# A change to a kernel

A Trainium2 kernel in raw Bass. Each change is traced through the code before it is run; then its result is given, and at the end why.

## The inputs

From the reference program:

~~~python
D_MODEL = 1024
BATCH = 1
SEQ = 512
DEPTH = 1
N_RET_HEADS = 8
RET_HEAD_DIM = D_MODEL // N_RET_HEADS
RET_WIDTH = N_RET_HEADS * RET_HEAD_DIM
RET_CHUNK = 128
ROPE_BASE = 10000.0
CONV_WIDTH = D_MODEL
CONV_GROUPS = 8
CONV_K = 3
FFN_HIDDEN = -(-8 * D_MODEL // (3 * 256)) * 256
EPS = 1e-6
N_MOD = 6
IN_SPLITS = [RET_WIDTH, RET_WIDTH, RET_WIDTH, RET_WIDTH,
             CONV_WIDTH, CONV_WIDTH, CONV_WIDTH,
             D_MODEL, D_MODEL]
IN_COLS = sum(IN_SPLITS)
N_DIFF_HEADS = 4
DIFF_HEAD_DIM = 64
DIFF_V_DIM = 2 * DIFF_HEAD_DIM
DIFF_WIDTH = N_DIFF_HEADS * DIFF_V_DIM
N_MLSTM_HEADS = 4
MLSTM_QK_DIM = 64
MLSTM_V_DIM = 128
MLSTM_WIDTH = N_MLSTM_HEADS * MLSTM_V_DIM
MIX_WIDTH = DIFF_WIDTH + MLSTM_WIDTH
CONV_WIDTH_2 = 4
CHUNK = 64
Q_BLOCK = 128
D_FF = 4 * D_MODEL
ROPE_THETA = 10000.0
IN_WIDTH = sum(IN_SIZES)
IN_OFFSETS = tuple(int(o) for o in np.cumsum(IN_SIZES)[:-1])
CONV_CH = 2 * N_MLSTM_HEADS * MLSTM_QK_DIM
_drawn_inputs = setup_inputs
def setup_inputs(seed=0):
    out = dict(first_inputs(seed))
    for name, value in second_inputs(seed + 1).items():
        if name != "x":
            out[name + "_2"] = value
    return out
def setup_inputs(seed=0):
    import zlib
    import numpy as np
    out = dict(_drawn_inputs(seed))
    spreads = {}
    factors = {'norm_mix_g': 8.0,
     'norm_ffn_g': 64.0,
     'conv_b_2': 8.0,
     'b_igate_2': 64.0,
     'lambda_k2_2': 6.128,
     'ret_w_out': 3.312}
    for name, (base, spread) in spreads.items():
        noise = np.random.default_rng([zlib.crc32(name.encode()), seed]).standard_normal(out[name].shape)
        drawn = base * np.exp(spread * noise) if base else spread * noise
        out[name] = __import__('jax').numpy.asarray(drawn.astype(out[name].dtype))
    for name, factor in factors.items():
        out[name] = (out[name] * factor).astype(out[name].dtype)
    return out
~~~

## The kernel

This version passes the check below. Parts that the changes do not touch are left out, as marked.

~~~python
from contextlib import ExitStack
import numpy as np
import concourse.bass as bass
from concourse import mybir
F32 = mybir.dt.float32
F32R = mybir.dt.float32r
ALU = mybir.AluOpType
ACT = mybir.ActivationFunctionType
AX = mybir.AxisListType
P = 128
D = 1024
S = 512
KC = D // P
NB = S // P
UC = 256
BUFS = 2
EPS = 1e-6
HEAD = 128
DQK = 64
BIG = 1e30
TRI = [512, 384, 256, 128]
TRI_AT = [0, 512, 896, 1152]
U_CONV = 0
U_COUT = 12
U_RET = 20
U_GA = 36
U_ROUT = 40
U_MIX = 44
U_FFN = 48
# ... lines 30 to 34 left out
U_MLP = 99
U_END = 131
X_H1, X_CV, X_RET, X_MRG, X_H2, X_HID, X_H3, X_O, X_H4, X_HID2 = 0, 4, 8, 12, 16, 20, 31, 35, 43, 47
C_ID, C_MS, C_MQ, C_COS2, C_SIN2, C_INVF = 0, 128, 256, 384, 896, 1408
C_ALL = C_INVF + 1
# ... lines 40 to 45 left out
Z_ALL = 9232
QAT = [0, 128, 384, 768]
LAMBDA_INIT = 0.2
def done(u):
    return u + 1 + BUFS
def free(u):
    return u + 1
class Steps:
    def __init__(self, eng, sem):
        self.eng, self.sem, self.n, self.at = eng, sem, 0, 0
    def link(self, ins):
        self.n += 1
        ins.then_inc(self.sem, 1)
        self.eng.wait_ge(self.sem, self.at + self.n)
    def loop(self, start, end, per):
        return _StepLoop(self, start, end, per)
class _StepLoop:
    def __init__(self, steps, start, end, per):
        self.s, self.start, self.end, self.per = steps, start, end, per
        self.ctx = ExitStack()
    def __enter__(self):
        i = self.ctx.enter_context(self.s.eng.Fori(self.start, self.end))
        self.was, self.n0 = self.s.at, self.s.n
        self.s.at = self.was + (i - self.start) * self.per if self.start else self.was + i * self.per
        return i
    def __exit__(self, *e):
        r = self.ctx.__exit__(*e)
        if e[0] is None:
            assert self.s.n - self.n0 == self.per, (self.s.n - self.n0, self.per)
            self.s.at = self.was
            self.s.n = self.n0 + self.per * (self.end - self.start)
        return r
def program(nc, t_in, out):
    ctx = ExitStack()
    with ctx:
        def sb(name, shape, dt=F32, c=ctx):
            return c.enter_context(nc.sbuf_tensor(name, shape, dt))
        X = sb("x_res", [P, KC, S])
# ... lines 84 to 87 left out
        ga_lo = sb("ga_lo", [P, KC, S], F32R)
        acc = sb("acc", [P, KC, S])
        con = sb("con", [P, C_ALL])
        col1 = sb("col1", [P, N1])
        col2 = sb("col2", [P, N2])
        cs = sb("cs", [P, KC])
        mod = sb("mod", [P, 48])
# ... lines 95 to 98 left out
        sqp = sb("sqp", [P, 2, S])
        rstd = sb("rstd", [P, S])
        tmp = sb("tmp", [P, 2, S])
        rope1 = sb("rope1", [P, 2, S])
        em2 = sb("em2", [P, S])
        pm_2 = sb("pm_2", [P, TRI[2]])
        Z = sb("work", [P, Z_ALL])
# ... lines 106 to 112 left out
        G = ctx.enter_context(nc.psum_tensor("gemm_ps", [P, 4, S], F32))
        T = ctx.enter_context(nc.psum_tensor("tail_ps", [P, 4, S], F32))
        sems = {}
        def sm(name):
            if name not in sems:
                sems[name] = ctx.enter_context(nc.semaphore(name))
            return sems[name]
        ident = con[:, C_ID:C_ID + P]
        mask_s, mask_q = con[:, C_MS:C_MS + P], con[:, C_MQ:C_MQ + P]
        cos2, sin2 = con[:, C_COS2:C_COS2 + S], con[:, C_SIN2:C_SIN2 + S]
        xin = acc[:, :, :].rearrange("p a b -> p (a b)").rearrange("p (b d) -> p b d", b=NB)
        prow1, prow2 = sqp[0:N1, 0, 0:P], par2[0:N2, 0:P]
        lam_row = small[0:1, 0:8]
        def zv(a, n, w):
            return Z[:, a:a + n * w].rearrange("p (n w) -> p n w", n=n)
        u_cv, cv = zv(0, 2, S), zv(2052, 2, S)
        u_pad = Z[:, 1024:1024 + 2 * 514].rearrange("p (n w) -> p n w", n=2)
        ada = zv(3076, 2, 2048)
        ada_sum = Z[:, 7172:7172 + 2048]
        FIRST_SLOTS = 6
        def ada_first(t):
            k = t % FIRST_SLOTS
            return att[:, 2048 * k:2048 * (k + 1)] if k < 4 else ada[:, k - 4]
        qq, kk, sw, gg = zv(0, 2, S), zv(1024, 2, S), zv(3072, 2, S), zv(4096, 2, S)
        vv = zv(2048, NB, UC)
        decay = zv(5120, 2, S)
        pp = [Z[:, 6144 + 1280 * h:6144 + 1280 * (h + 1)] for h in range(2)]
        v_mean = small[:, 8:16]
        pp_blocks = [[q[:, TRI_AT[b]:TRI_AT[b] + TRI[b]] for b in range(NB)] for q in pp]
        sga = zv(0, KC, S)
        xg = zv(4096, KC, S)
        gate = zv(0, 2, S)
        q2, k2 = zv(0, 4, S), zv(2048, 4, S)
        mqk = [zv(4096, 2, S), zv(5120, 2, S)]
        mo = zv(6144, 4, S)
        m_pad = Z[:, 8192:8192 + 2 * 515].rearrange("p (n w) -> p n w", n=2)
        vd, vm = [acc[:, 4 * i:4 * i + 4, :] for i in range(2)]
        out_tok = Z[:, 0:NB * D].rearrange("p (b d) -> p b d", b=NB)
        small_rope = sqp[:, 1]
        xr = acc
        pr = [[att[:, 1280 * (2 * k + c):1280 * (2 * k + c + 1)] for c in range(2)] for k in range(2)]
        pt, dsq, drs = att[:, 5120:6400], att[:, 6400:6400 + S], att[:, 6400 + S:6400 + 2 * S]
        sums = [small[:, 40:48], small[:, 8:16]]
        nmax = [small[:, 48:56], small[:, 16:24]]
        row_top = small[:, 56:60]
        r12_col = small[:, 60:64]
        pm = [rope1[:, 0], rope1[:, 1, 0:TRI[1]], pm_2[:, :], rope1[:, 1, TRI[1]:S]]
        nm, nmd = [Z[:, 8192 + S * k:8192 + S * (k + 1)] for k in range(2)]
        i_row, f_row, f_row2, lf_row, b_row, m_row, one_row, zero_row = [Z[0:4, S * k:S * (k + 1)] for k in range(8)]
        nm_row, bm_row = par2[0:4, 0:S], tmp[0:4, 1]
        gain12 = small[:, 24:32]
        a_col, nlam, dgain = small[:, 16:32], small[:, 34:35], small[:, 35:36]
        def sel(h):
            return ident[0:4, h:h + 1].to_broadcast([4, P])
        spare = Z[:, Z_ALL - 2 * S:Z_ALL].rearrange("p (n w) -> p n w", n=2)
        norm_tmp = [tmp[:, :, :], u_cv]
        sq_sum = [rope1[:, 0], rope1[:, 1]]
        POOL_SQ = {k: (1, k in (4, 16, 20, 24)) for k in (4, 5, 6, 16, 17, 18, 20, 21, 22, 24, 25, 26)}
        POOL_SQ.update({k: (k % 2, k < 10) for k in range(8, 14)})
        POOL_SQ = {k: POOL_SQ[k] for k in sorted(POOL_SQ)}
        def bc2(ap):
            return ap.unsqueeze(1).to_broadcast([P, 2, S])
        def ps(p):
            return G[:, 2 * p:2 * p + 2, :]
        def sq_buf(k):
            return sqp[:, :, :] if k % 2 == 0 else (u_cv if k < 4 else spare)
        def w(name):
            return t_in[name][0].rearrange("(t p) n -> p t n", p=P)
        S_BANK = [(0, 0), (1, 0), (2, 0), (1, 384)]
        Q_BANK = [(1, 384), (2, 0), (1, 0), (0, 0)]
        def turned(h, b):
            q, at = S_BANK[b]
            if h == 3:
                return T[:, q, at:at + TRI[b]]
            return (T[:, 3, 0:S], G[:, 3, 0:TRI[1]], T[:, 3, 0:TRI[2]], G[:, 3, TRI[1]:S])[b]
        def pv_bank(h):
            return G[:, 3] if h < 3 else T[:, 3]
        def var_bank(h):
            return T[:, 3] if h < 3 else T[:, 0]
        block = ctx.enter_context(nc.Block())
        @block.sync
        def _(sp):
            def at(n):
                return n if isinstance(n, int) else sp.snap(n)
            def load(u, p, src, kc=KC):
                sp.wait_ge(sm("lo_split"), free(u))
                sp.sem_inc(sm("loads"), 1)
                sp.dma_start(raw[:, p, 0:kc], src).then_inc(sm(f"raw_in{p}"), 16)
            def pair(name, n):
                return w(name)[:, :, bass.ds(at(n), UC)]
# ... lines 203 to 212 left out
            def load_ada_first(t):
                if t >= FIRST_SLOTS:
                    sp.wait_ge(sm("ada_used"), done(t - FIRST_SLOTS))
                sp.dma_start(ada_first(t), t_in["ada_w"][0][t * P:(t + 1) * P, 0:2048])\
                    .then_inc(sm(f"ada_first{t % FIRST_SLOTS}"), 16)
            def load_ada(a, p, third, t):
                src = t_in["ada_w"][0][bass.ds(at(t * P), P), third * 2048:(third + 1) * 2048]
                sp.wait_ge(sm("ada_used"), free(a))
                sp.sem_inc(sm("loads"), 1)
                sp.dma_start(ada[:, p], src).then_inc(sm(f"ada_in{p}"), 16)
# ... lines 223 to 240 left out
            with sp.Fori(0, 2) as i:
                for k in range(6):
                    if k < 5:
                        col = (6144, 5120, 4096)[(k + 1) % 3] + (k + 1) // 3 * UC
                        load(U_CONV + 6 * i + k + 1, (k + 1) % 2, pair("w_in", col + i * 2 * UC))
                    else:
                        load(U_CONV + 6 * i + 6, 0, pair("w_in", 6144 + 2 * UC + i * (8192 - 6144 - 2 * UC)))
                    if k < 4:
# ... lines 249 to 272 left out
            def ffn_loads(u, base, pairs, kc):
                with sp.Fori(0, pairs) as i:
                    load(u + 2 * i, 0, pair("ffn_w_gate", base * P + i * UC))
                    load(u + 2 * i + 1, 1, pair("ffn_w_up", base * P + i * UC))
                with sp.Fori(0, 2) as i:
                    for m in range(2):
                        src = t_in["ffn_w_down"][0][bass.ds(at(base * P), kc * P), bass.ds(at(i * 2 * UC + m * UC), UC)]
                        load(u + 2 * pairs + 2 * i + m, m, src.rearrange("(t p) n -> p t n", p=P), kc)
# ... lines 281 to 283 left out
            for k, kind in enumerate(IN2):
                u = U_IN2 + k
                if kind == "gates":
                    sp.wait_ge(sm("lo_split"), free(u))
                    src = w("w_in_2")[:, :, 3072:3080].rearrange("p t (g c) -> p t g c", g=2)
                    for g in range(2):
                        sp.dma_start(raw[:, u % 2, :, 32 * g:32 * g + 4], src[:, :, g, :])\
                            .then_inc(sm("gate_w_in" if g else f"raw_in{u % 2}"), 16)
                else:
                    load(u, u % 2, pair("w_in_2", IN2_COL[kind]))
            for m in range(4):
                load(U_OUT2 + m, (U_OUT2 + m) % 2, pair("w_out_2", m * UC))
            with sp.Fori(0, 4) as g:
                for m in range(8):
                    u = U_MLP + 8 * g + m
                    p = (U_MLP + m) % 2
                    if m < 4:
                        load(u, p, pair("w_up_2", g * D + m * UC))
                    else:
                        src = t_in["w_down_2"][0][bass.ds(at(g * D), D), (m - 4) * UC:(m - 3) * UC]
                        load(u, p, src.rearrange("(t p) n -> p t n", p=P))
# ... lines 305 to 311 left out
        def _(pool):
            TWO_PI = 2 * np.pi
            parts, rest = [], TWO_PI
            for k in range(3):
                q = 2.0 ** (np.floor(np.log2(rest)) - 7)
                parts.append(float(np.floor(rest / q) * q))
                rest -= parts[-1]
            parts.append(float(np.float32(rest)))
            ROUND = 1.5 * 2.0 ** 23
            step = Steps(pool, sm("pool_step"))
            step.link(pool.memset(u_pad[:, :, 0:2], 0.0))
            step.link(pool.memset(ones[:, :], 1.0))
            pool.sem_inc(sm("pads"), 1)
            pool.wait_ge(sm("rstd_ready"), 1)
            pool.wait_ge(sm("x_ready"), 8)
            for j in range(4):
                pool.tensor_tensor(xr[:, 2 * j:2 * j + 2], X[:, 2 * j:2 * j + 2], bc2(rstd[:, :]), ALU.mult)\
                    .then_inc(sm("xr_ready"), 1)
            ang, n, prod = rope1[:, 0], rope1[:, 1], small_rope
            pool.wait_ge(sm("pos_in"), 16)
            pool.wait_ge(sm("con_in"), 16)
            pool.wait_ge(sm("sq_used"), 4)
            step.link(pool.tensor_copy(ang, rope1[:, 1].bitcast(mybir.dt.int32)))
            step.link(pool.tensor_scalar(ang, ang, con[:, C_INVF:C_INVF + 1], None, ALU.mult))
            for turn in range(2):
                step.link(pool.tensor_scalar(n, ang, float(1 / TWO_PI), ROUND, ALU.mult, ALU.add))
                step.link(pool.tensor_scalar(n, n, -ROUND, None, ALU.add))
                for part in parts:
                    step.link(pool.tensor_scalar(prod, n, part, None, ALU.mult))
                    step.link(pool.tensor_tensor(ang, ang, prod, ALU.subtract))
            step.link(pool.tensor_scalar(n, ang, float(np.pi / 2), -TWO_PI, ALU.is_gt, ALU.mult))
            step.link(pool.tensor_tensor(n, n, ang, ALU.add))
            step.link(pool.tensor_scalar(n, n, float(np.pi / 2), 3.1415925, ALU.add, ALU.min))
            step.link(pool.tensor_scalar(n, n, -3.1415925, None, ALU.max))
            step.link(pool.tensor_scalar(ang, ang, 3.1415925, -3.1415925, ALU.min, ALU.max))
            pool.sem_inc(sm("angles"), 1)
            for k in POOL_SQ:
                if k == 16:
                    pool.wait_ge(sm("rstd_ready"), 3)
                    pool.wait_ge(sm("x_split"), X_H3 + 4)
                    for j in range(4):
                        xp = X[:, 2 * j:2 * j + 2]
                        step.link(pool.tensor_tensor(xp, xp, bc2(rope1[:, 0]), ALU.mult))
                        for c in (2 * j, 2 * j + 1):
                            ins = pool.tensor_scalar(X[:, c], X[:, c], col1[:, 64 + c:65 + c], None, ALU.mult)
                        ins.then_inc(sm("x_block1"), 1)
                        pool.wait_ge(sm("x_block1"), j + 1)
                pool.wait_ge(sm("sq_ready"), k + 1)
                s, (o, first) = sq_buf(k), POOL_SQ[k]
                if first:
                    pool.tensor_tensor(sq_sum[o], s[:, 0], s[:, 1], ALU.add).then_inc(sm("sq_used"), 1)
                else:
                    step.link(pool.tensor_tensor(sq_sum[o], sq_sum[o], s[:, 0], ALU.add))
                    pool.tensor_tensor(sq_sum[o], sq_sum[o], s[:, 1], ALU.add).then_inc(sm("sq_used"), 1)
                pool.wait_ge(sm("sq_used"), k + 1)
        @block.scalar
        def _(act):
            step = Steps(act, sm("act_step"))
            a = act.activation
            def hi(u, p):
                act.wait_ge(sm(f"raw_in{p}"), 8 * u - 8 * p + 16)
                act.wait_ge(sm("unit_done"), free(u))
                a(w_hi[:, p], raw[:, p], ACT.Copy).then_inc(sm("hi_split"), 1)
            def split_hi(dst, src, scale=1.0):
                return a(dst, src, ACT.Copy, scale=scale).then_inc(sm("x_hi"), 1)
            def rms(n_sq, bank, dst=rstd, width=D, ready="rstd_ready"):
                act.wait_ge(sm("sq_used"), n_sq)
                step.link(a(dst[:, :], T[:, bank], ACT.Ln, scale=1.0 / width, bias=EPS))
                a(dst[:, :], dst[:, :], ACT.Exp, scale=-0.5).then_inc(sm(ready), 1)
            def squares(k, src):
                if k >= 2:
                    act.wait_ge(sm("sq_used"), k - 1)
                a(sq_buf(k), src, ACT.Square).then_inc(sm("sq_ready"), 1)
# ... lines 385 to 429 left out
            with step.loop(0, 4, 1) as i:
                u = U_RET + 4 * i
                for m in range(2):
# ... lines 433 to 435 left out
                    if m == 0:
                        act.wait_ge(sm("evac"), free(u) + 1)
                    else:
                        act.wait_ge(sm("rotated"), 2 * i + 1)
                    a(sw[64:128], G[0:64, 2 * m:2 * m + 2], ACT.Copy)
# ... lines 441 to 478 left out
            def ffn_up(u, pairs, xb):
                with act.Fori(0, pairs) as i:
                    hi(u + 2 * i + 1, 1)
                    act.wait_ge(sm("unit_done"), done(u + 2 * i))
                    act.wait_ge(sm("evac"), free(u + 2 * i) + 1)
                    a(gate, ps(0), ACT.Silu).then_inc(sm("gate_ready"), 1)
                    hi(u + 2 * i + 2, 0)
                    act.wait_ge(sm("evac"), done(u + 2 * i + 1))
                    split_hi(ga_hi[:, bass.ds(2 * i, 2), :], tmp[:, :, :])
# ... lines 488 to 514 left out
            step.link(a(rstd[:, :], rstd[:, :], ACT.Ln, scale=1.0 / D, bias=EPS))
            a(rstd[:, :], rstd[:, :], ACT.Exp, scale=-0.5).then_inc(sm("rstd2_ready"), 1)
            act.wait_ge(sm("lam_dots"), 1)
            a(lam_row[:, 2:4], lam_row[:, 0:2], ACT.Exp).then_inc(sm("lam_exp"), 1)
# ... lines 519 to 534 left out
            for k in range(5):
# ... lines 536 to 545 left out
                if k in (0, 1):
                    act.wait_ge(sm("evac"), done(u))
                    i = k
                    for n in range(2):
                        ins = a(mqk[i][:, n], m_pad[:, n, 0:S], ACT.Identity,
                                scale=col2[:, 32 + 2 * i + n:33 + 2 * i + n], bias=col2[:, 48 + 2 * i + n:49 + 2 * i + n])
                    ins.then_inc(sm("mconv0"), 1)
                if k in (1, 2):
# ... lines 554 to 557 left out
            for h in range(4):
# ... lines 559 to 582 left out
                split_hi(ga_hi[:, 4 + h], tmp[:, 0])
            def softmax_exp(h, c):
                bank = T if c == 0 else G
                act.wait_ge(sm("nmax"), 2 * h + c + 1)
                for b in range(NB):
                    wd = P * (b + 1)
                    q, at = Q_BANK[b]
                    k = slice(4 * c + b, 4 * c + b + 1)
                    ins = a(pr[h % 2][c][:, QAT[b]:QAT[b] + wd], bank[:, q, at:at + wd], ACT.Exp, scale=DQK ** -0.5,
                            bias=nmax[h % 2][:, k], accum_out=sums[h % 2][:, k])
                ins.then_inc(sm("p_ready"), 1)
            def turned_copy(h, blocks):
                for b in blocks:
                    ins = a(pt[:, TRI_AT[b]:TRI_AT[b] + TRI[b]], turned(h, b), ACT.Copy)
                ins.then_inc(sm("pt_ready"), 1)
            hi(U_OUT2 + 1, (U_OUT2 + 1) % 2)
            softmax_exp(0, 0)
            softmax_exp(0, 1)
            for h in range(4):
                act.wait_ge(sm("p_turned"), 2 * h + 1)
                turned_copy(h, (0, 1, 3))
                if h == 0:
                    softmax_exp(1, 0)
                act.wait_ge(sm("p_turned"), 2 * h + 2)
                turned_copy(h, (2,))
                if 1 <= h < 3:
                    softmax_exp(h + 1, 0)
                if h < 3:
                    softmax_exp(h + 1, 1)
                act.wait_ge(sm("dpv_done"), h + 1)
                a(dsq, pv_bank(h), ACT.Square).then_inc(sm("dsq_ready"), 1)
                act.wait_ge(sm("dvar_done"), h + 1)
                step.link(a(drs, var_bank(h), ACT.Ln, scale=1.0 / HEAD, bias=EPS))
                a(drs, drs, ACT.Exp, scale=-0.5).then_inc(sm("d_rstd"), 1)
                act.wait_ge(sm("d_out"), h + 1)
                split_hi(ga_hi[:, h], tmp[:, h % 2], scale=dgain[:, 0:1])
            for j in range(4):
                u = U_OUT2 + j
                if j < 3:
                    hi(u + 2, u % 2)
                act.wait_ge(sm("evac"), done(u))
                squares(16 + j, acc[:, 2 * j:2 * j + 2])
            rms(20, 0)
            for j in range(4):
                act.wait_ge(sm("x_new"), j + 1)
                for n in range(2):
                    c = 2 * j + n
                    ins = a(h2_hi[:, c], X[:, c], ACT.Copy, scale=col2[:, 16 + c:17 + c])
                ins.then_inc(sm("x_hi"), 1)
                squares(20 + j, X[:, 2 * j:2 * j + 2])
            def mlp_up(u):
                for m in range(4):
                    p = (U_MLP + m) % 2
                    hi(u + m + 1, 1 - p)
                    if isinstance(u, int) and u == U_MLP and m == 0:
                        rms(24, 1)
                    act.wait_ge(sm("evac"), done(u + m))
                    a(ga_hi[:, 2 * m:2 * m + 2], tmp[:, :, :], ACT.Square).then_inc(sm("x_hi"), 1)
            def mlp(u):
                mlp_up(u)
                for m in range(4):
                    hi(u + 5 + m, (U_MLP + m + 1) % 2)
# ... lines 645 to 648 left out
            for j in range(4):
# ... lines 650 to 652 left out
                act.wait_ge(sm("evac"), done(u))
                squares(24 + j, acc[:, 2 * j:2 * j + 2])
            rms(28, 0)
            for j in range(4):
# ... lines 657 to 661 left out
        def _(dve):
# ... lines 663 to 666 left out
            def lo(u, p):
                dve.wait_ge(sm("hi_split"), u + 1)
                tt(w_lo[:, p], raw[:, p], w_hi[:, p].bitcast(F32), ALU.subtract).then_inc(sm("lo_split"), 1)
            def evacuated(u):
                dve.wait_ge(sm("evac"), done(u - 1))
                dve.sem_inc(sm("evac"), 1)
            def split_lo(k, dst, src, hi_part):
                dve.wait_ge(sm("x_hi"), k + 1)
                tt(dst, src, hi_part.bitcast(F32), ALU.subtract).then_inc(sm("x_split"), 1)
                dve.wait_ge(sm("x_split"), k + 1)
            def ada_add(a, p, t):
                dve.wait_ge(sm(f"ada_in{p}"), 8 * (a - KC) - 8 * p + 16)
                stt(ada_sum, ada[:, p], cs[:, bass.ds(t, 1)], ada_sum, ALU.mult, ALU.add).then_inc(sm("ada_used"), 1)
                dve.wait_ge(sm("ada_used"), done(a))
            def ada_cols(third):
                dve.wait_ge(sm("mod_done"), third)
                step.link(tt(mod[:, 16 * third:16 * third + 16], T[:, 0, 0:16],
                             col1[:, 16 * third:16 * third + 16], ALU.add))
# ... lines 685 to 692 left out
            dve.wait_ge(sm("turned2"), 1)
            cp(col2[:, :], T[:, 2, 0:N2]).then_inc(sm("col2_ready"), 1)
            dve.wait_ge(sm("col2_ready"), 1)
            tt(gain12, col1[:, 64:72], col2[:, 0:8], ALU.mult).then_inc(sm("gain12_ready"), 1)
            dve.wait_ge(sm("gain12_ready"), 1)
            dve.wait_ge(sm("xr_ready"), 4)
# ... lines 699 to 752 left out
            with dve.Fori(0, 4) as i:
# ... lines 754 to 760 left out
                dve.wait_ge(sm("unit_done"), done(u + 1))
                tt(acc[:, bass.ds(2 * i, 2), :], ps(1), tmp[:, :, :], ALU.mult).then_inc(sm("evac"), 1)
            ada_cols(2)
            step.link(stt(gs[:, 8:16], mod[:, 32:40], 1.0, col1[:, 56:64], ALU.add, ALU.mult))
            dve.wait_ge(sm("rope_ready"), 1)
            lo(U_RET + 1, 1)
            with step.loop(0, 4, 5) as i:
                u = U_RET + 4 * i
                for m, dst in ((0, qq), (1, kk)):
                    if m == 1:
                        lo(u + 2, 0)
                    dve.wait_ge(sm("swapped"), 2 * i + m + 1)
                    tt(dst, ps(m), bc2(rope1[:, 0]), ALU.mult).then_inc(sm("evac"), 1)
                    step.link(tt(sw, sw, bc2(rope1[:, 1]), ALU.mult))
                    dve.wait_ge(sm("evac"), done(u + m))
                    tt(dst, dst, sw, ALU.add).then_inc(sm("rotated"), 1)
                lo(u + 3, 1)
                def decayed(h):
                    dve.wait_ge(sm("scores"), 2 * i + h + 1)
                    for b in range(NB):
                        bank, at = S_BANK[b]
                        ins = tt(pp[h][:, TRI_AT[b]:TRI_AT[b] + TRI[b]], T[:, bank, at:at + TRI[b]],
                                 decay[:, h, 0:TRI[b]], ALU.mult)
                    ins.then_inc(sm("scores_used"), 1)
# ... lines 785 to 807 left out
            with dve.Fori(0, 2) as i:
                for m in range(2):
# ... lines 810 to 813 left out
                    dve.wait_ge(sm("evac"), done(u))
                    tt(tmp[:, :, :], tmp[:, :, :], acc[:, c, :], ALU.add).then_inc(sm("merged"), 1)
                    dve.wait_ge(sm("merged"), 2 * i + m + 1)
                    split_lo(X_MRG + 2 * i + m, h_lo[:, c, :], tmp[:, :, :], h_hi[:, c, :])
                    lo(u + 2, m)
            def add_pair(u, j, p, gain):
                dve.wait_ge(sm("unit_done"), done(u))
                for n in range(2):
                    c = bass.ds(2 * j + n, 1) if not isinstance(j, int) else slice(2 * j + n, 2 * j + n + 1)
                    gcol = mod[:, bass.ds(gain + 2 * j + n, 1)]
                    ins = stt(X[:, c, :][:, 0], G[:, 2 * p + n], gcol, X[:, c, :][:, 0], ALU.mult, ALU.add)
                ins.then_inc(sm("evac"), 1)
            for j in range(4):
# ... lines 827 to 833 left out
                step.link(ins)
            dve.wait_ge(sm("rstd_ready"), 2)
            for j in range(5):
                if j < 4:
                    tt(norm_tmp[j % 2], xg[:, 2 * j:2 * j + 2], bc2(rstd[:, :]), ALU.mult).then_inc(sm("x32"), 1)
                if j >= 1:
                    dve.wait_ge(sm("x32"), 4 + j)
# ... lines 841 to 847 left out
            def ffn_up(u, pairs, xk, gk):
                with dve.Fori(0, pairs) as i:
                    lo(u + 2 * i + 1, 1)
                    dve.wait_ge(sm("gate_ready"), gk + i + 1)
                    evacuated(u + 2 * i)
                    lo(u + 2 * i + 2, 0)
                    dve.wait_ge(sm("unit_done"), done(u + 2 * i + 1))
                    tt(tmp[:, :, :], ps(1), gate, ALU.mult).then_inc(sm("evac"), 1)
                    dve.wait_ge(sm("evac"), done(u + 2 * i + 1))
                    split_lo(xk + i, ga_lo[:, bass.ds(2 * i, 2), :], tmp[:, :, :], ga_hi[:, bass.ds(2 * i, 2), :])
# ... lines 858 to 865 left out
            ffn_up(U_FFN + 24, 3, X_HID + 8, 8)
            def scaled_lo(k, dst, hi_part, gain, j):
                dve.wait_ge(sm("x_hi"), k + 1)
                for n in range(2):
                    c = 2 * j + n
                    ins = stt(dst[:, c], X[:, c], gain[:, c:c + 1], hi_part[:, c].bitcast(F32), ALU.mult, ALU.subtract)
                ins.then_inc(sm("x_split"), 1)
                dve.wait_ge(sm("x_split"), k + 1)
# ... lines 874 to 887 left out
            r1 = rope1[:, 0]
            dve.wait_ge(sm("rstd_ready"), 3)
            step.link(tt(rstd[:, :], r1, r1, ALU.mult))
            tt(rstd[:, :], rstd[:, :], T[:, 1], ALU.mult).then_inc(sm("sq2_ready"), 1)
            dve.wait_ge(sm("rstd2_ready"), 1)
            tt(rstd[:, :], rstd[:, :], r1, ALU.mult).then_inc(sm("r12_ready"), 1)
            dve.wait_ge(sm("r12_ready"), 1)
            def evac2(k):
                u, kind = U_IN2 + k, IN2[k]
                p = u % 2
                if kind[:2] in ("dq", "dk"):
                    n = ("dq0", "dk0", "dq1", "dk1").index(kind)
                    dst = (q2, k2)[n % 2][:, 2 * (n // 2):2 * (n // 2) + 2]
                    dve.wait_ge(sm("swapped2"), n + 1)
                    tt(dst, ps(p), bc2(cos2), ALU.mult).then_inc(sm("evac"), 1)
                    step.link(tt(sqp[:, :, :], sqp[:, :, :], bc2(sin2), ALU.mult))
                    dve.wait_ge(sm("evac"), done(u))
                    tt(dst, dst, sqp[:, :, :], ALU.add).then_inc(sm("rotated2"), 1)
                elif kind[1] == "v":
                    dst, n = (vd if kind[0] == "d" else vm), int(kind[2])
# ... lines 908 to 915 left out
                elif kind in ("mq", "mk"):
# ... lines 917 to 919 left out
                    if i == 1:
                        dve.wait_ge(sm("mconv"), 1)
                    tt(m_pad[:, :, 3:3 + S], ps(p), bc2(rstd[:, :]), ALU.mult).then_inc(sm("evac"), 1)
                    dve.wait_ge(sm("evac"), done(u))
                    dve.wait_ge(sm("mconv0"), i + 1)
# ... lines 925 to 932 left out
                elif kind == "gates":
                    dve.wait_ge(sm("unit_done"), done(u))
                    tt(i_row, G[0:4, 2 * p], rstd[0:4, :], ALU.mult)
                    tt(f_row, G[32:36, 2 * p], rstd[32:36, :], ALU.mult).then_inc(sm("evac"), 1)
                else:
                    n = int(kind[2])
                    dve.wait_ge(sm("unit_done"), done(u))
                    tt(mo[:, 2 * n:2 * n + 2], ps(p), bc2(rstd[:, :]), ALU.mult).then_inc(sm("evac"), 1)
            for k in range(5):
                u = U_IN2 + k
# ... lines 943 to 980 left out
            for h in range(4):
# ... lines 982 to 1002 left out
                dve.wait_ge(sm("mo_ready"), 1 + h // 2)
                stt(tmp[:, 0], tmp[:, 0], col2[:, 53 + h:54 + h], mo[:, h], ALU.mult, ALU.mult).then_inc(sm("m_out"), 1)
                dve.wait_ge(sm("m_out"), h + 1)
                split_lo(X_O + h, ga_lo[:, 4 + h], tmp[:, 0], ga_hi[:, 4 + h])
            evac2(12)
            lo(U_OUT2 + 1, (U_OUT2 + 1) % 2)
            def row_max(h, c):
                bank = T if c == 0 else G
                dve.wait_ge(sm("dscores"), 2 * h + c + 1)
                for b in range(NB):
# ... lines 1013 to 1046 left out
                tt(tmp[:, h % 2], pv_bank(h), drs, ALU.mult).then_inc(sm("d_out"), 1)
                dve.wait_ge(sm("d_out"), h + 1)
                dve.wait_ge(sm("x_hi"), X_O + 4 + h + 1)
                stt(ga_lo[:, h], tmp[:, h % 2], dgain[:, 0:1], ga_hi[:, h].bitcast(F32), ALU.mult, ALU.subtract)\
                    .then_inc(sm("x_split"), 1)
                dve.wait_ge(sm("x_split"), X_O + 4 + h + 1)
            for j in range(4):
                u = U_OUT2 + j
                if j >= 1:
                    lo(u + 1, (u + 1) % 2)
                dve.wait_ge(sm("unit_done"), done(u))
                cp(acc[:, 2 * j:2 * j + 2], ps(u % 2)).then_inc(sm("evac"), 1)
            dve.wait_ge(sm("rstd_ready"), 4)
            dve.wait_ge(sm("x_block1"), 4)
            for j in range(5):
                if j < 4:
                    step.link(tt(tmp[:, :, :], acc[:, 2 * j:2 * j + 2], bc2(rstd[:, :]), ALU.mult))
                    for n in range(2):
                        c = 2 * j + n
                        ins = stt(X[:, c], tmp[:, n], col2[:, 8 + c:9 + c], X[:, c], ALU.mult, ALU.add)
                    ins.then_inc(sm("x_new"), 1)
                    dve.wait_ge(sm("x_new"), j + 1)
                if j >= 1:
                    scaled_lo(X_H4 + j - 1, h2_lo, h2_hi, col2[:, 16:24], j - 1)
            def mlp_up(u, xk):
                for m in range(4):
                    p = (U_MLP + m) % 2
                    lo(u + m + 1, 1 - p)
                    dve.wait_ge(sm("unit_done"), done(u + m))
                    dve.wait_ge(sm("rstd_ready"), 5)
                    stt(tmp[:, :, :], ps(p), 0.0, bc2(rstd[:, :]), ALU.max, ALU.mult).then_inc(sm("evac"), 1)
                    dve.wait_ge(sm("evac"), done(u + m))
                    step.link(tt(gate, tmp[:, :, :], tmp[:, :, :], ALU.mult))
                    split_lo(xk + m, ga_lo[:, 2 * m:2 * m + 2], gate, ga_hi[:, 2 * m:2 * m + 2])
            def mlp_down(u, m, first=False):
                dve.wait_ge(sm("unit_done"), done(u))
                if first:
                    cp(acc[:, 2 * m:2 * m + 2], ps((U_MLP + m) % 2)).then_inc(sm("evac"), 1)
                    return
                tt(acc[:, 2 * m:2 * m + 2], ps((U_MLP + m) % 2), acc[:, 2 * m:2 * m + 2], ALU.add)\
                    .then_inc(sm("evac"), 1)
            def mlp(u, xk, first=False):
                mlp_up(u, xk)
                for m in range(4):
                    lo(u + 5 + m, (U_MLP + m + 1) % 2)
                    mlp_down(u + 4 + m, m, first)
            mlp(U_MLP, X_HID2, True)
            with step.loop(1, 3, 4) as g:
                mlp(U_MLP + 8 * g, X_HID2 + 4 * g)
            mlp_up(U_MLP + 24, X_HID2 + 12)
            for m in range(4):
                u = U_MLP + 28 + m
                if u + 1 < U_END:
                    lo(u + 1, (u + 1) % 2)
                mlp_down(u, m)
            dve.wait_ge(sm("rstd_ready"), 6)
            for j in range(4):
                t = acc[:, 2 * j:2 * j + 2]
                step.link(tt(t, t, bc2(rstd[:, :]), ALU.mult))
                for n in range(2):
                    c = 2 * j + n
                    ins = stt(t[:, n], t[:, n], col2[:, 24 + c:25 + c], X[:, c], ALU.mult, ALU.add)
                ins.then_inc(sm("result"), 1)
        @block.tensor
        def _(pe):
            mm = pe.matmul
            def begin(u, first=False):
                pe.wait_ge(sm("lo_split"), done(u))
                pe.wait_ge(sm("evac"), free(u))
            def unit(u, p, xh, xl, kc=KC, xk=None, order=None):
                begin(u)
                order = order or list(range(kc))
                for a, t in enumerate(order):
                    if xk is not None and a % 2 == 0:
                        pe.wait_ge(sm("x_split"), xk + a // 2 + 1)
                    for n in range(2):
                        c = slice(n * P, (n + 1) * P)
                        for q, (wt, x) in enumerate(((w_hi, xh), (w_hi, xl), (w_lo, xh))):
                            ins = mm(G[:, 2 * p + n], wt[:, p, t, c], x[:, t], start=(a == 0 and q == 0),
                                     stop=(a == kc - 1 and q == 2))
                ins.then_inc(sm("unit_done"), 1)
            def value_block(p, b, xh, xl):
                o = G[:, 2 * p + b // 2, (b % 2) * UC:(b % 2 + 1) * UC]
                for t in range(KC):
                    for q, (x, wt) in enumerate(((xh, w_hi), (xl, w_hi), (xh, w_lo))):
                        ins = mm(o, x[:, t, b * P:(b + 1) * P], wt[:, p, t, :], start=(t == 0 and q == 0),
                                 stop=(t == KC - 1 and q == 2))
                return ins
            def stats(k, bank, first, last):
                pe.wait_ge(sm("sq_ready"), k + 1)
                for n in range(2):
                    ins = mm(T[:, bank], ones[:, :], sq_buf(k)[:, n], start=(first and n == 0), stop=(last and n == 1),
                             skip_group_check=True)
                ins.then_inc(sm("sq_used"), 1)
            def chunk_sum(n_sq, bank, o):
                pe.wait_ge(sm("sq_used"), n_sq)
                mm(T[:, bank], ones[:, :], sq_sum[o], start=True, stop=False, skip_group_check=True)
            def causal_sum(o, vals, at, probs):
                for b in range(NB):
                    ins = mm(o[:, P * b:S], vals[:, b, at:at + P], probs[b],
                             start=(b == 0), stop=(b == NB - 1), skip_group_check=True)
                return ins
            def mod_cols(third):
                for k in range(16):
                    ins = mm(T[:, 0, k:k + 1], ada_sum[:, k * P:(k + 1) * P], ones[:, 0:1], start=True, stop=True)
                ins.then_inc(sm("mod_done"), 1)
# ... lines 1153 to 1168 left out
            pe.wait_ge(sm("col2_ready"), 1)
            pe.wait_ge(sm("rstd_ready"), 1)
            for j in range(4):
                for k in (2 * j, 2 * j + 1, 8 + 2 * j, 9 + 2 * j):
                    ins = mm(T[:, j, k:k + 1], ada_sum[:, k * P:(k + 1) * P], ones[:, 0:1], start=True, stop=True)
                ins.then_inc(sm("mod1_part"), 1)
            with pe.Fori(0, 2) as i:
                for k in range(6):
                    unit(U_CONV + 6 * i + k, k % 2, h_hi, h_lo, xk=X_H1 if k == 0 else None)
            pe.wait_ge(sm("ada_used"), done(15))
            mod_cols(1)
# ... lines 1180 to 1189 left out
                def scores(h):
                    for b in range(NB):
                        bank, at = S_BANK[b]
                        ins = mm(T[:, bank, at:at + TRI[b]], kk[:, h, b * P:(b + 1) * P], qq[:, h, b * P:S],
                                 start=True, stop=True)
                    ins.then_inc(sm("scores"), 1)
# ... lines 1196 to 1203 left out
                def g_tile(n):
                    for t in range(KC):
                        for q, (wt, x) in enumerate(((w_hi, h_hi), (w_hi, h_lo), (w_lo, h_hi))):
                            ins = mm(G[:, 2 + n], wt[:, 1, t, n * P:(n + 1) * P], x[:, t], start=(t == 0 and q == 0),
                                     stop=(t == KC - 1 and q == 2))
                    return ins
# ... lines 1210 to 1232 left out
            def ffn(u, pairs):
                with pe.Fori(0, pairs) as i:
                    unit(u + 2 * i, 0, h_hi, h_lo, xk=X_H2)
                    unit(u + 2 * i + 1, 1, h_hi, h_lo)
# ... lines 1237 to 1312 left out
            def dscores(h, c):
                bank = T if c == 0 else G
                r = slice(DQK * c, DQK * c + DQK)
                for b in range(NB):
                    q, at = Q_BANK[b]
                    ins = mm(bank[:, q, at:at + P * (b + 1)], q2[r, h, b * P:(b + 1) * P], k2[r, h, 0:P * (b + 1)],
                             start=True, stop=True)
                ins.then_inc(sm("dscores"), 1)
            def turn(h, blocks):
                for kb in blocks:
                    for b in range(kb, NB):
                        ins = pe.transpose(turned(h, kb)[:, (b - kb) * P:(b - kb + 1) * P],
                                           pr[h % 2][0][:, QAT[b] + kb * P:QAT[b] + (kb + 1) * P], ident)
                ins.then_inc(sm("p_turned"), 1)
            def d_values(h):
                causal_sum(pv_bank(h), vd, h * P, [pt[:, TRI_AT[b]:TRI_AT[b] + TRI[b]] for b in range(NB)])\
                    .then_inc(sm("dpv_done"), 1)
            def d_norm(h):
                pe.wait_ge(sm("dsq_ready"), h + 1)
                mm(var_bank(h), ones[:, :], dsq, start=True, stop=True).then_inc(sm("dvar_done"), 1)
# ... lines 1333 to 1353 left out
            def out_chunks(u, first, chunks):
                p = u % 2
                for a, t in enumerate(chunks):
                    for n in range(2):
                        for q, (wt, x) in enumerate(((w_hi, ga_hi), (w_hi, ga_lo), (w_lo, ga_hi))):
                            ins = mm(G[:, 2 * p + n], wt[:, p, t, n * P:(n + 1) * P], x[:, t],
                                     start=(first and a == 0 and q == 0), stop=(chunks[-1] == 3 and t == 3 and q == 2),
                                     skip_group_check=True)
                return ins
# ... lines 1363 to 1386 left out
            def mlp_group(u, first=False):
                for m in range(4):
                    unit(u + m, (U_MLP + m) % 2, h2_hi, h2_lo, xk=X_H4 if first and m == 0 else None)
                    if first and m == 0:
                        chunk_sum(23, 1, 1)
                        stats(23, 1, False, True)
            def mlp(u, xk, first=False):
                mlp_group(u, first)
                for m in range(4):
                    unit(u + 4 + m, (U_MLP + m) % 2, ga_hi, ga_lo, xk=xk if m == 0 else None)
            mlp(U_MLP, X_HID2, True)
            with pe.Fori(1, 3) as g:
                mlp(U_MLP + 8 * g, X_HID2 + 4 * g)
            mlp_group(U_MLP + 24)
            for j in range(4):
                u = U_MLP + 28 + j
                unit(u, u % 2, ga_hi, ga_lo, xk=X_HID2 + 12 if j == 0 else None)
            chunk_sum(27, 0, 1)
            stats(27, 0, False, True)
            pe.wait_ge(sm("evac"), done(U_END - 1))
            for j in range(4):
                pe.wait_ge(sm("result"), j + 1)
                if j >= 2:
                    pe.wait_ge(sm("out_ready"), j - 1)
                for b in range(NB):
                    for n in range(2):
                        ins = pe.transpose(G[:, 2 * (j % 2) + b // 2, (b % 2) * UC + n * P:(b % 2) * UC + (n + 1) * P],
                                           acc[:, 2 * j + n, b * P:(b + 1) * P], ident)
                ins.then_inc(sm("out_turned"), 1)
_INS = ["x", "c", "positions", "ada_w", "ada_b", "norm_mix_g", "w_in", "conv_w", "ret_w_out", "conv_w_out",
        "mix_w_out", "norm_ffn_g", "ffn_w_gate", "ffn_w_up", "ffn_w_down", "final_norm_g", "norm_mix_pre_2",
        "w_in_2", "conv_w_2", "conv_b_2", "b_igate_2", "b_fgate_2", "lambda_q1_2", "lambda_k1_2",
        "lambda_q2_2", "lambda_k2_2", "diff_norm_2", "mlstm_norm_2", "w_out_2", "norm_mix_post_2",
        "norm_mlp_pre_2", "w_up_2", "w_down_2", "norm_mlp_post_2"]
def constants():
    con = np.zeros((P, C_ALL), np.float32)
    p = np.arange(P)
# ... lines 1424 to 1438 left out
def kernel(**inputs):
# ... lines 1440 to 1445 left out
    for name, a in data.items():
        arrays[f"in_{name}_dram"] = a
        args[name] = nc.dram_tensor(f"in_{name}_dram", a.shape, mybir.dt.from_np(a.dtype), kind="ExternalInput").ap()
    out = nc.dram_tensor("out_0_dram", (1, S, D), F32, kind="ExternalOutput").ap()
# ... lines 1450 to 1453 left out
~~~

## The check

Each version is built for the chip and then run in the instruction-level simulator with its race detector on. The run must end, and the outputs must be finite and agree with the reference within bounds. A version can fail by a data race, a semaphore race, a deadlock, NaN or inf, wrong values, a read of memory that it has not written, or a refusal by the build. The simulator fills memory that was never written with NaN and refuses most reads of bytes that still belong to an earlier tile.

## Change 1, to the kernel above

~~~diff
--- before.py
+++ after.py
@@ -166,6 +166,7 @@
             return ident[0:4, h:h + 1].to_broadcast([4, P])
         spare = Z[:, Z_ALL - 2 * S:Z_ALL].rearrange("p (n w) -> p n w", n=2)
         norm_tmp = [tmp[:, :, :], u_cv]
+        pool_tmp = zv(4096, 2, S)
         sq_sum = [rope1[:, 0], rope1[:, 1]]
         POOL_SQ = {k: (1, k in (4, 16, 20, 24)) for k in (4, 5, 6, 16, 17, 18, 20, 21, 22, 24, 25, 26)}
         POOL_SQ.update({k: (k % 2, k < 10) for k in range(8, 14)})
@@ -345,6 +346,14 @@
             step.link(pool.tensor_scalar(n, n, -3.1415925, None, ALU.max))
             step.link(pool.tensor_scalar(ang, ang, 3.1415925, -3.1415925, ALU.min, ALU.max))
             pool.sem_inc(sm("angles"), 1)
+            def normed_add(dst, gain, ready):
+                step.link(pool.tensor_tensor(pool_tmp, acc[:, 6:8], bc2(rstd[:, :]), ALU.mult))
+                for n in range(2):
+                    ins = pool.tensor_scalar(pool_tmp[:, n], pool_tmp[:, n], col2[:, gain + 6 + n:gain + 7 + n], None,
+                                             ALU.mult)
+                step.link(ins)
+                pool.tensor_tensor(dst, pool_tmp, X[:, 6:8], ALU.add).then_inc(sm(ready), 1)
+                pool.wait_ge(sm(ready), 1)
             for k in POOL_SQ:
                 if k == 16:
                     pool.wait_ge(sm("rstd_ready"), 3)
@@ -356,6 +365,9 @@
                             ins = pool.tensor_scalar(X[:, c], X[:, c], col1[:, 64 + c:65 + c], None, ALU.mult)
                         ins.then_inc(sm("x_block1"), 1)
                         pool.wait_ge(sm("x_block1"), j + 1)
+                if k == 20:
+                    pool.wait_ge(sm("rstd_ready"), 4)
+                    normed_add(X[:, 6:8], 8, "x_new_last")
                 pool.wait_ge(sm("sq_ready"), k + 1)
                 s, (o, first) = sq_buf(k), POOL_SQ[k]
                 if first:
@@ -364,6 +376,8 @@
                     step.link(pool.tensor_tensor(sq_sum[o], sq_sum[o], s[:, 0], ALU.add))
                     pool.tensor_tensor(sq_sum[o], sq_sum[o], s[:, 1], ALU.add).then_inc(sm("sq_used"), 1)
                 pool.wait_ge(sm("sq_used"), k + 1)
+            pool.wait_ge(sm("rstd_ready"), 6)
+            normed_add(acc[:, 6:8], 24, "result_last")
         @block.scalar
         def _(act):
             step = Steps(act, sm("act_step"))
@@ -607,10 +621,12 @@
                 turned_copy(h, (2,))
                 if 1 <= h < 3:
                     softmax_exp(h + 1, 0)
-                if h < 3:
+                if h in (0, 2):
                     softmax_exp(h + 1, 1)
                 act.wait_ge(sm("dpv_done"), h + 1)
                 a(dsq, pv_bank(h), ACT.Square).then_inc(sm("dsq_ready"), 1)
+                if h == 1:
+                    softmax_exp(2, 1)
                 act.wait_ge(sm("dvar_done"), h + 1)
                 step.link(a(drs, var_bank(h), ACT.Ln, scale=1.0 / HEAD, bias=EPS))
                 a(drs, drs, ACT.Exp, scale=-0.5).then_inc(sm("d_rstd"), 1)
@@ -624,7 +640,10 @@
                 squares(16 + j, acc[:, 2 * j:2 * j + 2])
             rms(20, 0)
             for j in range(4):
-                act.wait_ge(sm("x_new"), j + 1)
+                if j < 3:
+                    act.wait_ge(sm("x_new"), j + 1)
+                else:
+                    act.wait_ge(sm("x_new_last"), 1)
                 for n in range(2):
                     c = 2 * j + n
                     ins = a(h2_hi[:, c], X[:, c], ACT.Copy, scale=col2[:, 16 + c:17 + c])
@@ -1059,13 +1078,15 @@
             dve.wait_ge(sm("rstd_ready"), 4)
             dve.wait_ge(sm("x_block1"), 4)
             for j in range(5):
-                if j < 4:
+                if j < 3:
                     step.link(tt(tmp[:, :, :], acc[:, 2 * j:2 * j + 2], bc2(rstd[:, :]), ALU.mult))
                     for n in range(2):
                         c = 2 * j + n
                         ins = stt(X[:, c], tmp[:, n], col2[:, 8 + c:9 + c], X[:, c], ALU.mult, ALU.add)
                     ins.then_inc(sm("x_new"), 1)
                     dve.wait_ge(sm("x_new"), j + 1)
+                if j == 4:
+                    dve.wait_ge(sm("x_new_last"), 1)
                 if j >= 1:
                     scaled_lo(X_H4 + j - 1, h2_lo, h2_hi, col2[:, 16:24], j - 1)
             def mlp_up(u, xk):
@@ -1100,7 +1121,7 @@
                     lo(u + 1, (u + 1) % 2)
                 mlp_down(u, m)
             dve.wait_ge(sm("rstd_ready"), 6)
-            for j in range(4):
+            for j in range(3):
                 t = acc[:, 2 * j:2 * j + 2]
                 step.link(tt(t, t, bc2(rstd[:, :]), ALU.mult))
                 for n in range(2):
@@ -1405,7 +1426,10 @@
             stats(27, 0, False, True)
             pe.wait_ge(sm("evac"), done(U_END - 1))
             for j in range(4):
-                pe.wait_ge(sm("result"), j + 1)
+                if j < 3:
+                    pe.wait_ge(sm("result"), j + 1)
+                else:
+                    pe.wait_ge(sm("result_last"), 1)
                 if j >= 2:
                     pe.wait_ge(sm("out_ready"), j - 1)
                 for b in range(NB):
~~~

### Trace

1. Hunks, in order.
 - `pool_tmp = zv(4096, 2, S)` is a view of Z columns 4096 to 5119.
 - `normed_add` on Pool reads `acc[:, 6:8]`, `rstd`, `col2` and `X[:, 6:8]`. It writes `pool_tmp` and `dst`, and uses `pool_step` and a ready semaphore.
 - Pool at k == 20 waits for `rstd_ready` 4 and calls it with `x_new_last`. After the loop it waits for 6 and calls it with `result_last`.
 - ACT moves `softmax_exp(2, 1)` behind the h = 1 `dsq` square.
 - ACT j = 3 waits on `x_new_last`.
 - DVE does three pairs instead of four, and waits on `x_new_last` at j == 4.
 - DVE's final loop does three pairs.
 - PE j = 3 waits on `result_last`.

2. Are the new Pool operands legal? All are SBUF and F32; none is PSUM. `tensor_tensor` with `bc2(rstd)` has the form of the existing `xr` instruction, and `tensor_scalar` with a [P,1] column the form of the `col1` one. Gain 8 gives `col2[:, 14:15]` and `[:, 15:16]`, the same as `8 + c` for c = 6, 7. Gain 24 gives columns 30 and 31, the same as `24 + c`. The arithmetic stays acc·rstd·gain + X, so only rounding can differ.

3. Order inside `normed_add`. The product is linked and waited for. The two `tensor_scalar` instructions touch disjoint halves, and only the second increments. Does that cover the first? The Trainium skill's GPSIMD page says each core takes the next instruction only when it has finished its share of the last, and an instruction completes when all eight cores are done. The second's completion therefore covers the first. The final add runs after that link, and its own ready semaphore is waited for before Pool goes on.

4. Who owns Z[4096:5120] at k = 20? `mqk[0]` holds it in the mLSTM part, `q2` and `k2` end at 4096, `mo` starts at 6144, and `spare` is 8208 to 9231. Readers of `mqk[0]` precede the `ga` values of heads 4 to 7, which precede the out units. ACT waits for `evac` of `done(U_OUT2 + 3)`, then squares, then `rms(20, 0)` raises `rstd_ready` to 4. Pool waits for 4, so the earlier uses are ordered. During the MLP, `gate` is Z[0:1024] and the square buffer in Z is `spare`. At the end `out_tok` is Z[0:4096], which stops exactly where `pool_tmp` starts. Allocation lines 84 to 87, 95 to 98 and 106 to 112 are left out, so where `h2_hi` and `h2_lo` lie is not printed. Between `gate` and `spare` there are 7184 columns, too few for both 4096-column tensors.

5. The first call's inputs. `acc[:, 6:8]` is written by DVE's `cp` at j = 3. ACT's evac wait and `rstd_ready` 4 order that before Pool. Its next writer is `mlp_down(U_MLP + 7, 3, first)`, after DVE's `dve.wait_ge(sm("x_new_last"), 1)`. `rstd` is next written by `rms(24, 1)`, which needs `sq_used` 24. That needs Pool's k = 20 increment, issued after the waited-for add. DVE's three reads of `rstd` are covered by ACT's `x_new` waits, up to 3. `col2` was written long before.

6. `X[:, 6:8]`. Pool itself wrote it in the k == 16 branch and waited for `x_block1` 4. DVE no longer touches it before j = 4. ACT's copy and `squares(23, ...)` come after `x_new_last` 1. `scaled_lo(X_H4 + 3, ...)` comes after DVE's wait at j == 4; at j = 3 the call handles pair 2, covered by its own `x_new` 3.

7. Can the Pool wait at k = 20 close a cycle? `rstd_ready` 4 needs `sq_used` 20: Pool's 16, 17 and 18 plus the square handled elsewhere, all before k = 20. ACT's `squares(22)` needs `sq_used` 21, which Pool gives after the add. ACT's j = 3 wait needs only the add. Pool's k = 20 `sq_ready` 21 needs `x_new` 1 from DVE, which needs nothing new. The chain is acyclic.

8. Counts: does anything still expect `x_new` 4 or `result` 4? The printed ACT, DVE and PE waits are adapted: `x_new` reaches 3 and `result` reaches 3. Left-out lines could hold another waiter; none is visible. In DVE's j = 3 trip the old `step.link` disappears, but `Steps` counts at build time, so no number goes stale.

9. The second call. `rms(28, 0)` follows all four squares and needs `sq_used` 28, so `rstd_ready` 6 follows ACT's read of `acc[:, 6:8]` and DVE's last `mlp_down`. Pool has passed k = 26 by then in program order. Its write of `acc[:, 6:8]` is disjoint from DVE's pairs 0 to 2. PE turns pair 3 only after `result_last` 1. Nothing in the printed lines overwrites `rstd` afterwards.

10. PE at j = 3 also needs `out_ready` 2, which depends on earlier turned pairs. Pool's call waits for none of those, so no loop exists there.

11. The ACT move at h = 1. Old order: `softmax_exp(2,0)`, `softmax_exp(2,1)`, wait `dpv_done` 2, square. New order: `(2,0)`, wait `dpv_done` 2, square, `(2,1)`. Calls for h = 0 and h = 2 stay, so each head is still done once and `p_ready` keeps its order: (2,1) is still the sixth.

12. Could `dpv_done` 2 need `p_ready` 6? `d_values(1)` needs `pt`, whose ACT copies come before the wait. It would be blocked only if PE first placed work that needs `softmax_exp(2, 1)` done. `turn(2, ...)` writes G bank 3, which `d_values(1)` overwrites through `pv_bank(1)`, while ACT copies `turned(2, ...)` only in the next trip. So turn(2) has to follow `d_values(1)`. `dscores(3, 1)` in front of it would also block, since it reuses the G banks; PE lines 1333 to 1353 are left out, so this stays unseen.

13. Could an order once implied be lost? `dsq_ready` 2 used to imply that `(2,1)` had left G banks 0 to 2. A PE write of `dscores(3, 1)` guarded only by `dsq_ready` would now race; one guarded by `p_ready` or `d_rstd` would not. The guard is in the left-out lines. DVE's combining step (1013 to 1046) is unseen too. If DVE waits for `p_ready` 6 before the h = 1 `d_out`, ACT still reaches `(2,1)` first, because past the `dpv_done` 2 wait of step 12 it needs only `nmax` 6, which the old order required even earlier.

14. Buffers in the move: `pr[0][1]` is att 1280 to 2559, `dsq` is 6400 to 6911 and `drs` starts at 6912, so they are disjoint. ACT now reads G banks 0 to 2 while PE may write `var_bank(1)`, T bank 3. These are different banks, so there is no collision.

15. Weighing. No printed line fails. The riskiest new access is Pool's in-place write of `X[:, 6:8]`, closed by ACT's and DVE's waits on `x_new_last`, with `rstd` protected by `sq_used` 24. What remains is the unseen PE guard around the moved softmax: first a race on G, then a deadlock. The forecast is a pass.

Verdict before the run: it passes the check (chance of passing: 82 in 100).

### Result

The version passed the check.

## Why change 1 passed

A near version failed with a data race:

~~~text
RaceCondition: Single-core race (core 0)
WRITE(work) without proper synchronization with prior op WRITE(work) which is Pool instruction #85, but this WRITE is only synchronized with Pool instructions through #84.
Prior Instruction I-890 :  PL TensorTensor wait:S[rstd_ready]>=6 out=[dt.float32@work_set+2048:[[9232, 128], [1, 1024]]] in=[dt.float32@acc_set+3072:[[4096, 128], [1, 1024]], dt.float32@rstd_set:[[512, 128], [0, 2], [1, 512]]] op=AluOpType.mult  update:S[pool_step]++1
[cut]
~~~

From that version to this one:

~~~diff
--- before.py
+++ after.py
@@ -167,5 +167,5 @@
         spare = Z[:, Z_ALL - 2 * S:Z_ALL].rearrange("p (n w) -> p n w", n=2)
         norm_tmp = [tmp[:, :, :], u_cv]
-        pool_tmp = zv(2048, 2, S)
+        pool_tmp = zv(4096, 2, S)
         sq_sum = [rope1[:, 0], rope1[:, 1]]
         POOL_SQ = {k: (1, k in (4, 16, 20, 24)) for k in (4, 5, 6, 16, 17, 18, 20, 21, 22, 24, 25, 26)}
~~~

The easiest place to break was the scratch of the second `normed_add`. It runs after `rstd_ready` 6, when the result may at the same time be gathered in `out_tok = Z[:, 0:NB * D]`, that is Z columns 0 to 4095. `pool_tmp = zv(4096, 2, S)` takes columns 4096 to 5119, so the two regions meet but do not overlap.

The near version had `pool_tmp = zv(2048, 2, S)`, columns 2048 to 3071, which is exactly token block 2 of `out_tok`. Its message names Pool's I-890, a `mult` of `acc` columns from 3072 by `rstd` into `work_set+2048`, after `rstd_ready` 6: the first product of the second call. Another write of `work` was synchronized with Pool only through #84, one short of that #85. The printed part of the message does not name this second write. It is likely the copy of an early output pair from PSUM into `out_tok`: pairs 0 to 2 wait on `result`, which says nothing about Pool's second `normed_add`. The copying lines are left out.

The rule comes from the message and the code: two writes to the same bytes by different engines need to be ordered, here by a wait. Here separate columns make that wait unnecessary.

The trace in hindsight. The forecast was right. Step 4 decided it: `out_tok` "stops exactly where `pool_tmp` starts". Step 15 instead named the write of `X[:, 6:8]` as the riskiest access.

One statement in step 4 is false: "the `ga` values of heads 4 to 7". There are four mLSTM heads, 0 to 3; the slots are `ga_hi[:, 4 + h]`, 4 to 7. Its "too few for both 4096-column tensors" is true (8192 against 7184) but leaves room for one of `h2_hi` and `h2_lo`.

Steps 12 and 13 rested on left-out PE and DVE lines, step 8 on no unseen waiter. The simulator run settles those doubts, and the placement in step 4, for this program; it settles nothing about the chip.

To carry over. When work moves to another engine with scratch inside a shared buffer, list the views of that buffer live at each call, the last call included, and compare column ranges with any view whose writer does not wait for that engine.
